# A change to a kernel

A Trainium2 kernel in raw Bass. Each change is traced through the code before it is run; then its result is given, and at the end why.

## The inputs

From the reference program:

~~~python
D_MODEL = 1024
BATCH = 1
SEQ = 1024
DEPTH = 1
DEC_BATCH = 8
DEC_SEQ = 1
PAST_LEN = 8192
PAGE_SIZE = 128
EPS = 1e-6
Q_BLOCK = 128
MLA_HEADS = 8
MLA_NOPE = 64
MLA_ROPE = 32
MLA_V = 64
Q_LORA = 256
KV_LORA = 128
ROPE_BASE = 10000.0
MLA_SCALE = (MLA_NOPE + MLA_ROPE) ** -0.5
DSA_HEADS = 8
DSA_HEAD_DIM = 64
DSA_SCALE = DSA_HEAD_DIM ** -0.5
IDX_HEADS = 8
IDX_DIM = 64
IDX_TOPK_MAX = 256
REL_BUCKETS = 32
REL_MAX_DIST = 128
N_EXPERTS = 64
TOP_K = 6
N_GROUPS = 8
TOPK_GROUPS = 4
D_EXPERT = 256
D_SHARED = 256
ROUTED_SCALE = 2.5
EXPERT_BLOCK = 128
MLA_OUT = MLA_HEADS * MLA_V
DSA_OUT = DSA_HEADS * DSA_HEAD_DIM
MIX_WIDTH = MLA_OUT + DSA_OUT
IN_SIZES = (Q_LORA, KV_LORA, MLA_ROPE, DSA_OUT, DSA_OUT, DSA_OUT, IDX_HEADS * IDX_DIM, IDX_DIM, IDX_HEADS)
D_IN = Q_LORA + KV_LORA + MLA_ROPE + 3 * DSA_OUT + IDX_HEADS * IDX_DIM + IDX_DIM + IDX_HEADS
kernel_name = 'hymba_mla_dsa_moe_adaln_step'
~~~

## The kernel

This version passes the check below. Parts that the changes do not touch are left out, as marked.

~~~python
import math
from contextlib import ExitStack
import numpy as np
import concourse.bass as bass
from concourse import mybir
F32 = mybir.dt.float32
I32 = mybir.dt.int32
U32 = mybir.dt.uint32
BF16 = mybir.dt.bfloat16
ALU = mybir.AluOpType
ACT = mybir.ActivationFunctionType
AX = mybir.AxisListType
RMAX = bass.bass_isa.ReduceOp.max
P = 128
D = 1024
KD = D // P
SEQ, NS, PAST, PAGE = 1024, 8, 8192, 128
NT = SEQ // P
NTOK = SEQ + NS
NPG = PAST // PAGE
EPS = 1e-6
H, NOPE, ROPE, VD = 8, 64, 32, 64
QK = NOPE + ROPE
QL, KVL, IDX = 256, 128, 64
# ... lines 25 to 28 left out
NE, TK, NG, TKG, DE = 64, 6, 8, 4, 256
# ... lines 30 to 35 left out
GRP = 64
NQ = -(-(NE + (NTOK * TK - NE) // GRP) // 4)
NQ += NQ % 2
NBLK = 2 * NQ
# ... lines 40 to 46 left out
def shape_constants():
# ... lines 48 to 100 left out
    at, cols, n = {}, [], 0
    for k, v in c.items():
        at[k] = (n, v.shape[1])
# ... lines 104 to 115 left out
def build(nc, T):
    root = ExitStack()
    with root:
        sem_cache = {}
        def sem(name):
            if name not in sem_cache:
                sem_cache[name] = nc.alloc_semaphore(name)
            return sem_cache[name]
        stage_name = [""]
        def alloc(ctx):
            def sb(name, shape, dt=F32):
                return ctx.enter_context(nc.sbuf_tensor(stage_name[0] + name, shape, dt))
            def ps(name, dt=F32):
                return ctx.enter_context(nc.psum_tensor(stage_name[0] + name, [P, 512], dt))
            return sb, ps
        sb, _ = alloc(root)
        K = sb("K", [P, CONST.shape[1]])
        G = {"K": K, "c": lambda k: K[:, CONST_AT[k][0]:CONST_AT[k][0] + CONST_AT[k][1]]}
        for n in ("Aa", "Ba", "Af", "Bf"):
            G[n] = sb(n, [P, KD, NC9])
        G["lg"] = sb("lg", [P, NT + 1, NE])
        G["gate"] = sb("gate", [P, NT + 1, TK])
        G["slot"] = sb("slot", [P, NT + 1, 8], I32)
        G["expert"] = sb("expert", [5, P], I32)
        G["loads"] = sb("loads", [1, 4 * NQ], I32)
        G["nblk"] = sb("nblk", [1, 2], I32)
        G["list"] = sb("list", [P, NBLK], I32)
# ... lines 143 to 145 left out
        G["thr"] = sb("sthr", [P, NS // 2])
        G["gpos"], G["grow"] = sb("gpos", [P, 16]), sb("grow", [P, 16], I32)
        for st in (stage_ada, stage_in, stage_index, stage_prompt, stage_out, stage_dispatch, stage_routed,
                   stage_combine):
            stage_name[0] = st.__name__[6:] + "_"
            if st is stage_ada:
# ... lines 152 to 157 stand in the diff
                st(nc, T, G, sem, *alloc(ctx))
# ... lines 159 to 164 stand in the diff
def serial(eng, s):
    n = [0]
    def link(ins):
        n[0] += 1
        ins.then_inc(s, 1)
        eng.wait_ge(s, n[0])
    return link
def stage_ada(nc, T, G, sem, sb, ps):
# ... lines 173 to 186 left out
    s_sc, s_cT, s_cTs, s_mm, s_mod, s_out, s_z = (sem("ada_" + n) for n in ("silu", "cT", "cTs", "mm", "mod", "out", "z"))
    s_tr, s_gt, s_v = sem("ada_tr"), sem("ada_gt"), sem("ada_v")
    with nc.Block() as block:
        @block.sync
        def _(sp):
# ... lines 192 to 196 left out
            for k in range(KD):
# ... lines 198 to 200 left out
                if k == 0:
                    sp.wait_ge(s_z, 1)
# ... lines 203 to 213 left out
        def _(act):
            act.wait_ge(s_c, 64)
            act.activation(sc[:, :], cs[:, :], ACT.Sigmoid).then_inc(s_sc, 1)
            act.wait_ge(s_w[(KD - 1) % NW], 16 * ((KD - 1) // NW + 1))
            for (a, b), s in zip(in_cols(), G["s_win"]):
                act.dma_start(G["Win"][:, :, a:b], T["w_in"][0, :, a:b].rearrange("(k p) n -> p k n", p=P)).then_inc(s, 16)
        @block.tensor
        def _(pe):
# ... lines 222 to 226 left out
            pe.transpose(pg[:, 0:2 * KD], gr[:, :], c("ident")[0:2 * KD, 0:2 * KD]).then_inc(s_gt, 1)
            pe.wait_ge(s_cTs, 1)
            pe.wait_ge(s_z, 1)
# ... lines 230 to 242 left out
        def _(dve):
# ... lines 244 to 247 left out
            dve.sem_inc(s_z, 1)
# ... lines 249 to 272 left out
def stage_in(nc, T, G, sem, sb, ps):
    c = G["c"]
    NTT = NT + 1
# ... lines 276 to 283 left out
    st, epst = sb("st", [P, 4, NTT]), sb("epst", [P, 1])
# ... lines 285 to 301 left out
    pA = pv
    cols = in_cols()
    s_ss, s_rs, s_xn, s_t, s_h, s_p, s_e, s_eps, s_b, s_w2, s_v = (
        sem("in_" + n) for n in ("ss", "rstd", "xn", "t", "h", "p", "evac", "eps", "b", "weights", "v"))
    s_x, s_wc, s_cs = sem("in_x"), G["s_win"], [sem("in_cs0"), sem("in_cs1")]
    s_o, s_qT, s_ckT, s_q, s_root, s_rooted, s_rows, s_tT, s_te, s_rd, s_vc = (
        sem("mx_" + n) for n in ("o", "qT", "ckT", "q", "root", "rooted", "rows", "tT", "te", "stored", "vm"))
    NROOT = 7
    xp, xs = T["x_prompt"][0], T["x_sample"].rearrange("b s d -> (b s) d")
    with nc.Block() as block:
# ... lines 312 to 365 left out
        def _(act):
            def norm_x(t):
# ... lines 368 to 373 left out
                act.activation(xn[t % 2][0:R, :], x[0:R, :], ACT.Square, accum_out=st[0:R, 0, t:t + 1]).then_inc(s_ss, 1)
                act.wait_ge(s_ss, t + 1)
                act.activation(st[0:R, 1, t:t + 1], st[0:R, 0, t:t + 1], ACT.Sqrt, scale=1.0 / D, bias=epst[0:R, 0:1]).then_inc(s_rs, 1)
                act.wait_ge(s_rs, 2 * t + 2)
                act.activation(xn[t % 2][0:R, :], x[0:R, :], ACT.Copy, scale=st[0:R, 2, t:t + 1]).then_inc(s_xn, 1)
            def roots(t, which):
                for j in which:
                    w, cnt = ((QL, 1), (KVL, 1), (ROPE, 1), (64, 16), (64, 8), (32, 8), (64, 8))[j]
# ... lines 382 to 437 left out
        def _(pe):
# ... lines 439 to 496 left out
            def low_rank_turn(t):
# ... lines 498 to 506 left out
                pe.transpose(pA[:, 256:256 + R], ckv[t % 2][0:R, :], I).then_inc(s_ckT, 1)
# ... lines 508 to 533 left out
        def _(dve):
            done = [0]
            def go(ins):
                done[0] += 1
                ins.then_inc(s_v, 1)
            def link(ins):
                go(ins)
                dve.wait_ge(s_v, done[0])
            n = [0]
            def norm(parts, src, cnt, w, R):
                s3 = sq[0:R, 0:cnt * w].rearrange("p (c w) -> p c w", c=cnt)
                link(dve.tensor_tensor(s3, src, src, ALU.mult))
                dve.tensor_reduce(r16[0:R, 0, 0:cnt], s3, AX.X, ALU.add).then_inc(s_root, 1)
# ... lines 547 to 553 left out
                dve.wait_ge(s_v, done[0])
# ... lines 555 to 564 left out
            def root_x(t):
                if t < NTT:
                    dve.wait_ge(s_rs, 2 * t + 1)
                    dve.reciprocal(st[0:R_[t], 2, t:t + 1], st[0:R_[t], 1, t:t + 1]).then_inc(s_rs, 1)
# ... lines 569 to 629 left out
def stage_prompt(nc, T, G, sem, sb, ps):
    FIRST = TOPK // P
    widths = [(i + 1) * P for i in range(NT)]
    at = [sum(widths[FIRST:i]) for i in range(NT)]
    U = sb("U", [P, sum(widths[FIRST:])])
    thr = sb("thrU", [P, NT - FIRST], I32)
    ctxw, sbw, _ = scoped(nc)
    with ctxw:
        W = sbw("W", [P, U.shape[1]], I32)
        ctx, sb1, ps1 = scoped(nc)
        with ctx:
            prompt_scores(nc, T, G, sem, sb1, ps1, U, W, FIRST, widths, at)
        ctx, sb1, ps1 = scoped(nc)
        with ctx:
            sample_mla(nc, T, G, sem, sb1, ps1, G["pagef"], W, thr, FIRST, widths, at)
    ctx, sb1, ps1 = scoped(nc)
    with ctx:
        attend(nc, T, G, sem, sb1, ps1, U, thr, FIRST, widths, at)
def bias_rows(T):
    return T["ysh"].rearrange("a b -> (a b)")[0:P * H * 384]
def prompt_scores(nc, T, G, sem, sb, ps, U, W, FIRST, widths, at):
# ... lines 651 to 660 left out
    s_k, s_wi, s_q, s_s, s_r, s_a, s_v, s_rel, s_bd, s_bv, s_bo, s_bt = (
# ... lines 662 to 664 left out
        def _(sp):
            sp.dma_start(kiT[:, :], T["tdT"][12, :, 0:SEQ]).then_inc(s_k, 16)
            for j in range(NSEL):
                i = FIRST + j
                if j >= 2:
                    sp.wait_ge(s_s, 4 * (j - 1))
                sp.wait_ge(s_q, 16 * j)
                sp.dma_start(qi[j % 2][:, :, :], T["tdT"][8:12, :, i * P:(i + 1) * P].rearrange("h d s -> d h s")).then_inc(s_q, 16)
                if j == 0:
                    sp.dma_start(wi[:, :, :], T["wi"][FIRST * P:SEQ, :].rearrange("(t p) h -> p t h", p=P)).then_inc(s_wi, 16)
                    sp.dma_start(rb[:, :], T["rel_bias"]).then_inc(s_rel, 16)
                    sp.dma_start(rb31[:, :], T["rel_bias"][NB_REL - 1:NB_REL, :].to_broadcast([NB_REL, H])).then_inc(s_rel, 16)
            sp.wait_ge(s_bv, 2)
            flat = T["score"].rearrange("a b -> (a b)")[0:H * 384]
            sp.dma_start(flat.rearrange("(h y) -> h y", h=H), vb[:, :]).then_inc(s_bo, 16)
            sp.wait_ge(s_bo, 16)
            sp.dma_start(bias_rows(T).rearrange("(p x) -> p x", p=P), flat.rearrange("(o x) -> o x", o=1).to_broadcast([P, H * 384])).then_inc(s_bt, 16)
            sp.wait_ge(s_bt, 16)
        @block.tensor
        def _(pe):
            pe.wait_ge(s_k, 16)
            for n in range(NPAIR):
                j, p = divmod(n, H // 2)
                if p == 0:
                    pe.wait_ge(s_q, 16 * (j + 1))
                if n >= 2:
                    pe.wait_ge(s_r, 2 * n - 2)
                w = widths[FIRST + j]
                for z in range(0, w, 512):
                    for a in range(2):
                        r = slice(64 * a, 64 * a + 64)
                        m = pe.matmul(pS[n % 2][a][z // 512][:, 0:min(512, w - z)], qi[j % 2][r, p, :], kiT[r, z:min(z + 512, w)],
                                      start=True, stop=True)
                m.then_inc(s_s, 1)
            pe.wait_ge(s_bd, 1)
            pe.wait_ge(s_r, 2 * NPAIR)
            pe.matmul(pS[0][0][0][0:H, 0:384], rb[:, :], c("rel_onehot")[0:NB_REL, :], start=True, stop=True).then_inc(s_bv, 1)
        @block.scalar
        def _(act):
            for n in range(NPAIR):
                w = widths[FIRST + n // 4]
                act.wait_ge(s_s, n + 1)
                for a in range(2):
                    h = 2 * n + a
                    if h >= 4:
                        act.wait_ge(s_a, h - 3)
                    for z in range(0, w, 512):
                        m = act.activation(rl[h % 4][:, z:min(z + 512, w)], pS[n % 2][a][z // 512][:, 0:min(512, w - z)],
                                           ACT.Relu, scale=IDX ** -0.5)
                    m.then_inc(s_r, 1)
            act.wait_ge(s_bv, 1)
            act.activation(vb[:, :], pS[0][0][0][0:H, 0:384], ACT.Copy).then_inc(s_bv, 1)
# ... lines 717 to 742 left out
def attend(nc, T, G, sem, sb, ps, U, thr, FIRST, widths, at):
# ... lines 744 to 758 left out
    eq, rank, ones = sb("eq", [P, SEQ]), sb("rank", [P, SEQ]), sb("onecol", [P, 1])
# ... lines 760 to 779 left out
    s_S, s_nm, s_P, s_T, s_evd, s_eva, s_O, s_on, s_row, s_mb, s_rs, s_mx, s_v, s_fin, s_bi = (sem("at_" + n) for n in names)
# ... lines 781 to 801 left out
    with nc.Block() as block:
# ... lines 803 to 862 left out
        def _(pe):
# ... lines 864 to 883 left out
            def turn(n):
                if n < NI:
                    pe.wait_ge(s_P, n + 1)
                for x in range(gfirst[n], gfirst[n + 1]):
                    a, b0, cnt, _ = groups[x]
# ... lines 889 to 943 left out
        def evac(eng, n, dve):
            for x in range(gfirst[n], gfirst[n + 1]):
                if on_dve[x] == dve:
                    a, b0, cnt, _ = groups[x]
# ... lines 948 to 1131 left out
def scoped(nc):
    ctx = ExitStack()
    def sb(name, shape, dt=F32):
        return ctx.enter_context(nc.sbuf_tensor(name, shape, dt))
    def ps(name, w=512):
        return ctx.enter_context(nc.psum_tensor(name, [P, w], F32))
    return ctx, sb, ps
def stage_index(nc, T, G, sem, sb, ps):
    c, pages, pagef, SD = G["c"], G["pages"], G["pagef"], G["SD"]
    NP2, NQ, NKI = NS // 2, 4, 8
    NG = NP2 * NQ
# ... lines 1143 to 1154 left out
    pT, pS, pZ = [ps(f"dT{i}") for i in range(4)], [ps("dS0"), ps("dS1")], [ps("dZ0"), ps("dZ1")]
    s_pg, s_q, s_idx, s_qt, s_qb, s_T, s_evd, s_eva, s_S, s_R, s_v, s_z, s_wx, s_wc, s_ws, s_sd = (
# ... lines 1157 to 1162 left out
        def _(sp):
            sp.dma_start(pages[:, :], T["page_table"].rearrange("(a b) p -> (b p) a", b=2), allow_slow_non_contiguous=True).then_inc(s_pg, 16)
            qi = T["p"][SEQ:NTOK, C_QI:C_QI + 512].rearrange("b (h d) -> b h d", h=H)
            for a in range(2):
                sp.dma_start(qr[:, :, a, :], qi).then_inc(s_q, 16)
            sp.dma_start(wf[:, :], T["wi"][SEQ:NTOK, :]).then_inc(s_q, 16)
            sp.dma_start(fk[:, :], fresh).then_inc(s_q, 16)
        @block.gpsimd
        def _(pool):
            pool.wait_ge(s_idx, 1)
            for g in range(NG):
                if g >= NKI:
                    pool.wait_ge(s_T, 4 * (g - NKI + 1))
                if g >= 4:
                    pool.wait_ge(s_k[(g - 4) % NKI], 16 * ((g - 4) // NKI + 1))
                pool.indirect_dma_start(out=KI[g % NKI][:, :, :].rearrange("p s d -> p (s d)"), out_offset=None, in_=idx_rows,
                                        in_offset=bass.IndirectOffsetOnAxis(ap=idx[:, g // NQ, g % NQ:g % NQ + 1], axis=0)).then_inc(s_k[g % NKI], 16)
# ... lines 1180 to 1229 left out
        def _(act):
            def evac(u):
                act.wait_ge(s_T, u + 1)
                if u >= 8:
                    act.wait_ge(s_S, (u - 8) // 4 + 1)
                act.activation(KT[u % 8][:, :], pT[u % 4][:, :], ACT.Copy).then_inc(s_eva, 1)
            evac(1)
            evac(3)
            for g in range(NG):
                if g + 1 < NG:
                    evac(4 * g + 5)
                    evac(4 * g + 7)
                act.wait_ge(s_S, g + 1)
                if g >= 2:
                    act.wait_ge(s_z, g - 1)
                act.activation(RL[g % 2][:, :], pS[g % 2][:, :], ACT.Relu, scale=IDX ** -0.5).then_inc(s_R, 1)
# ... lines 1246 to 1295 left out
def sample_mla(nc, T, G, sem, sb, ps, pagef, W, thr, FIRST, widths, at):
# ... lines 1297 to 1330 left out
    pO, pF, pD, pC = pN[:, 256:384], pN[:, 384:400], pN[:, 400:416], pN[:, 416:416 + NP2]
# ... lines 1332 to 1335 left out
     s_S, s_fin, s_mx, s_am, s_M, s_ex, s_pv, s_on, s_o2, s_tm, s_g, s_rr, s_ot, s_nc, s_or) = (sem("dm_" + n) for n in names)
# ... lines 1337 to 1368 left out
    NCG = 9 * NP2
    def slots_in(cg):
        return 16 if cg % 9 < 8 else 1
    first = [sum(slots_in(x) for x in range(cg)) for cg in range(NCG + 1)]
# ... lines 1373 to 1391 left out
    with nc.Block() as block:
        @block.sync
        def _(sp):
# ... lines 1395 to 1397 left out
            sp.dma_start(gkn[:, :], T["g_mla_kn"].to_broadcast([NS, NOPE])).then_inc(s_in, 16)
            for a in range(4):
                sp.dma_start(qr4[:, :, a, :], qsrc[:, :, NOPE:QK]).then_inc(s_in, 16)
            sp.wait_ge(s_z, 1)
# ... lines 1402 to 1419 left out
        def _(pool):
# ... lines 1421 to 1426 left out
            pool.sem_inc(s_z, 1)
            pool.wait_ge(s_idx, 1)
            def ropes(pr, j):
# ... lines 1430 to 1432 left out
                pool.indirect_dma_start(out=KC[rc % NKR][:, :, :].rearrange("p s d -> p (s d)"), out_offset=None, in_=kr_rows,
                                        in_offset=bass.IndirectOffsetOnAxis(ap=idx[:, pr, j:j + 1], axis=0)).then_inc(s_kr[rc % NKR], 16)
            def chunk(pr, j):
# ... lines 1436 to 1442 left out
                pool.indirect_dma_start(out=LC[(8 * pr + j) % NR][:, :, :].rearrange("p s d -> p (s d)"), out_offset=None, in_=lat_rows,
                                        in_offset=bass.IndirectOffsetOnAxis(ap=idx[:, pr, j:j + 1], axis=0)).then_inc(s_l[j], 16)
# ... lines 1445 to 1458 left out
        def _(pe):
            I8 = c("ident")[0:NS, 0:NS]
            pe.wait_ge(s_qt, 1)
            pe.wait_ge(s_in, 112)
# ... lines 1463 to 1474 left out
            def turn(u):
                if u >= len(uses):
                    return
                pr, ch, k, cnt = uses[u]
# ... lines 1479 to 1493 left out
            def products(u):
                pr, ch, k, cnt = uses[u]
# ... lines 1496 to 1525 left out
            def finish(pr, step):
                if step == 7:
                    pe.wait_ge(s_ex, 2 * (pr + 1))
# ... lines 1529 to 1553 left out
        def _(act):
# ... lines 1555 to 1565 left out
            def evac(u):
                if u >= len(uses):
                    return
                pr, ch, k, cnt = uses[u]
# ... lines 1570 to 1577 left out
                act.activation(LT[u % 3][0:r, 0:cnt * P], pT[0:r, 0:cnt * P], ACT.Copy).then_inc(s_ev, 1)
            def root(cg):
                n = slots_in(cg)
                act.wait_ge(s_red, first[cg + 1])
                act.activation(ssqc[cg % 2][:, 0:n, :], ssqc[cg % 2][:, 0:n, :], ACT.Sqrt, scale=1.0 / NOPE, bias=epst[:, 0:1]).then_inc(s_S, 1)
            def exps(pr):
# ... lines 1584 to 1586 left out
                for a in range(2):
                    r = slice(64 * a, 64 * a + 64)
                    act.activation(P16[r, :, 8 * a:8 * a + 8], num_[pr % 2][r, :, :], ACT.Exp).then_inc(s_ex, 1)
# ... lines 1590 to 1611 left out
        def _(dve):
            link = serial(dve, s_v)
            dve.wait_ge(s_in, 112)
# ... lines 1615 to 1729 left out
            def finish(pr, step):
# ... lines 1731 to 1747 left out
                elif step == 6:
                    dve.wait_ge(s_ex, 2 * (pr + 1))
# ... lines 1750 to 1798 left out
def stage_out(nc, T, G, sem, sb, ps):
# ... lines 1800 to 1803 left out
    gf = sb("gfr", [P, D])
# ... lines 1805 to 1810 left out
    junk, st, epst = sb("ojunk", [P, D]), sb("ost", [P, 3, NT + 1]), sb("oeps", [P, 1])
# ... lines 1812 to 1833 left out
    s_m, s_mt, s_mte, s_y, s_x1, s_ss, s_rt, s_h, s_ht, s_hte, s_r, s_lg, s_v, s_z, s_mi = (sem("ou_" + n) for n in names)
    s_in, s_xi, s_st = [sem("ou_i0"), sem("ou_i1")], [sem("ou_xi0"), sem("ou_xi1")], [sem("ou_s0"), sem("ou_s1")]
    s_w = [sem("ou_w0"), sem("ou_w1")]
    xp, xs = T["x_prompt"][0], T["x_sample"].rearrange("b s d -> (b s) d")
    with nc.Block() as block:
        @block.sync
        def _(sp):
            def constants():
                for j, n in ((2, "ga"), (3, "sf"), (4, "cf")):
                    sp.dma_start(mod[n][0][:, :], T["mod"][NS:NC9, j * D:(j + 1) * D].to_broadcast([P, D])).then_inc(s_m, 16)
                    sp.dma_start(mod[n][1][:, :], T["mod"][0:NS, j * D:(j + 1) * D]).then_inc(s_m, 16)
                sp.dma_start(gf[:, :], T["g_ffn_norm"].to_broadcast([P, D])).then_inc(s_m, 16)
                sp.dma_start(Wr[:, :, :], T["w_router"][0].rearrange("(k p) n -> p k n", p=P)).then_inc(s_m, 16)
# ... lines 1847 to 1856 left out
            for t, R in tiles():
                if t >= 2 and t < NT:
                    sp.wait_ge(s_y, 2 * (t - 1))
                if t < NT:
                    sp.dma_start(mT[t % 2][:, :, :], T["mixT"][:, t * P:(t + 1) * P].rearrange("(k p) s -> p k s", p=P)).then_inc(s_in[t % 2], 16)
# ... lines 1862 to 1880 left out
        def _(pool):
            def key(j):
                if j >= 4:
                    pool.wait_ge(s_sj, j - 3)
                pool.indirect_dma_start(out=KS[j % 4][:, :], out_offset=None, in_=k_rows,
                                        in_offset=bass.IndirectOffsetOnAxis(ap=grow[:, j:j + 1], axis=0)).then_inc(s_k[j], 16)
            def value(j):
                pool.indirect_dma_start(out=VS[j % 8][:, :], out_offset=None, in_=v_rows,
                                        in_offset=bass.IndirectOffsetOnAxis(ap=grow[:, j:j + 1], axis=0)).then_inc(s_vg[j // 8], 16)
# ... lines 1890 to 1902 left out
        def _(pe):
# ... lines 1904 to 1909 left out
            def out(t, R):
                if t < NT:
                    pe.wait_ge(s_in[t % 2], 16 * (t // 2 + 1))
# ... lines 1913 to 1936 left out
            def fresh_scores():
                pe.wait_ge(s_sf, 1)
                pe.matmul(pM[:, 64:128], c("ones")[0:NS, :], sfd[:, :, :].rearrange("b s h -> b (s h)"), start=True, stop=True).then_inc(s_sfp, 1)
# ... lines 1940 to 1974 left out
        def _(act):
# ... lines 1976 to 1988 left out
            act.wait_ge(s_z, 1)
            for t, R in tiles():
# ... lines 1991 to 1997 left out
                act.activation(junk[0:R, :], x1[0:R, t, :], ACT.Square, accum_out=st[0:R, 0, t:t + 1]).then_inc(s_ss, 1)
                act.wait_ge(s_ss, t + 1)
                act.activation(st[0:R, 1, t:t + 1], st[0:R, 0, t:t + 1], ACT.Sqrt, scale=1.0 / D, bias=epst[0:R, 0:1]).then_inc(s_rt, 1)
# ... lines 2001 to 2007 left out
        def _(dve):
            link = serial(dve, s_v)
            link(dve.memset(epst[:, :], EPS))
            dve.sem_inc(s_z, 1)
# ... lines 2012 to 2014 left out
            def relative_bias():
# ... lines 2016 to 2031 left out
                dve.tensor_tensor(sfd[:, :, :], sfr[:, :].unsqueeze(1).to_broadcast([NS, NS, H]),
                                  c("ident")[0:NS, 0:NS].unsqueeze(2).to_broadcast([NS, NS, H]), ALU.mult).then_inc(s_sf, 1)
# ... lines 2034 to 2049 left out
            def subtract_top():
# ... lines 2051 to 2054 left out
                dve.tensor_tensor(s4, s4, top[:, :, :].unsqueeze(2).to_broadcast([P, NS, 2, H]), ALU.subtract).then_inc(s_sub, 1)
# ... lines 2056 to 2072 left out
            dve.wait_ge(s_m, 128)
            A = mod["cf"]
            for a, R in ((0, P), (1, NS)):
                link(dve.scalar_tensor_tensor(out=A[a][0:R, :], in0=A[a][0:R, :], scalar=1.0, in1=gf[0:R, :], op0=ALU.add, op1=ALU.mult))
            for t, R in tiles():
# ... lines 2078 to 2094 left out
                if t:
                    dve.wait_ge(s_r, t)
                    dve.tensor_copy(lg[0:P, t - 1, :], pR[0:P, 0:NE]).then_inc(s_lg, 1)
                dve.wait_ge(s_rt, t + 1)
                link(dve.reciprocal(st[0:R, 2, t:t + 1], st[0:R, 1, t:t + 1]))
                link(dve.scalar_tensor_tensor(out=h2[t % 2][0:R, :], in0=x1[0:R, t, :], scalar=st[0:R, 2, t:t + 1], in1=A[a][0:R, :],
# ... lines 2101 to 2110 left out
                elif t == 5:
                    own(1)
                elif t == 6:
                    sample_rows()
            dve.wait_ge(s_r, NT + 1)
            dve.tensor_copy(lg[0:NS, NT, :], pR[0:NS, 0:NE]).then_inc(s_lg, 1)
def stage_dispatch(nc, T, G, sem, sb, ps):
# ... lines 2118 to 2127 stand in the diff
    reach, first = sb("greach", [P, 4]), sb("gfirst", [P, 4])
    cut, back, place, lane = sb("gcut", [P, 3]), sb("gback", [P, 1]), sb("gplace", [P, NTT, 8]), sb("glane", [P, NTT, 8])
# ... lines 2130 to 2139 stand in the diff
    sg, gu, av = ([sb(f"h{n}{i}", [P, w]) for i in range(2)] for n, w in (("sg", DE), ("gu", 2 * DE), ("av", DE)))
    pX, pG, pH, pY = ps("hT"), ps("hG"), ps("hA"), [ps("hO0"), ps("hO1")]
    s_hw, s_hxt, s_hxe, s_hgu, s_hsg, s_ha1, s_ha, s_hat, s_hate, s_hy, s_hye = (
# ... lines 2143 to 2150 stand in the diff
        @block.sync
        def _(sp):
            sp.dma_start(br[:, :], T["b_router"].to_broadcast([P, NE])).then_inc(s_in, 16)
            def load(m):
                if m >= 2:
                    sp.wait_ge(s_hxt, 2 * (m - 1))
                sp.dma_start(X[m % 2][:, :], T["h2"][m * P:(m + 1) * P, :]).then_inc(s_hx[m % 2], 16)
            load(0)
            sp.dma_start(WG[:, :, :], T["w_s_gu"][0].rearrange("(k p) n -> p k n", p=P)).then_inc(s_hw, 16)
            load(1)
            sp.dma_start(WD[:, :, :], T["w_s_down"][0].rearrange("(k p) n -> p k n", p=P)).then_inc(s_hwd, 16)
            sp.dma_start(gf[:, :], T["mod"][NS:NC9, 5 * D:6 * D].to_broadcast([P, D])).then_inc(s_hm, 16)
# ... lines 2163 to 2168 stand in the diff
            def take_x(m):
                if m < NTT:
                    for n in range(2):
                        act.wait_ge(s_hxt, 2 * m + n + 1)
                        if m >= 2:
                            act.wait_ge(s_hgu, m - 1)
                        act.activation(XT[m % 2][:, 4 * n:4 * n + 4, :], pX[:, :].rearrange("p (k r) -> p k r", k=4), ACT.Copy).then_inc(s_hxe, 1)
            def take_gu(m):
# ... lines 2177 to 2179 left out
                act.activation(sg[m % 2][:, :], pG[:, 0:DE], ACT.Sigmoid).then_inc(s_hsg, 1)
# ... lines 2181 to 2186 left out
            def take_y(m):
                if m >= 2:
                    act.wait_ge(s_hz, 2 * (m - 1))
                for n in range(2):
                    act.wait_ge(s_hy, 2 * m + n + 1)
                    act.activation(Y[m % 2][:, n * 512:(n + 1) * 512], pY[n][:, :], ACT.Copy).then_inc(s_hye, 1)
# ... lines 2193 to 2202 left out
        def _(pool):
            pool.wait_ge(s_hm, 32)
            def add_shared(m):
                R = P if m < NT else NS
                pool.wait_ge(s_hye, 2 * (m + 1))
                pool.tensor_tensor(Y[m % 2][0:R, :], Y[m % 2][0:R, :], gf[:, :] if m < NT else gfs[:, :], ALU.mult).then_inc(s_hz, 1)
                pool.wait_ge(s_hz, 2 * m + 1)
                pool.tensor_tensor(z[0:R, m, :], z[0:R, m, :], Y[m % 2][0:R, :], ALU.add).then_inc(s_hz, 1)
            for m in range(NTT):
                pool.wait_ge(s_hsg, 2 * m + 2)
                pool.tensor_tensor(sg[m % 2][:, :], sg[m % 2][:, :], gu[m % 2][:, 0:DE], ALU.mult).then_inc(s_ha1, 1)
                pool.wait_ge(s_ha1, m + 1)
# ... lines 2215 to 2223 stand in the diff
                if m >= NTT:
                    return
                if n == 0:
                    pe.wait_ge(s_hx[m % 2], 16 * (m // 2 + 1))
                if 2 * m + n:
                    pe.wait_ge(s_hxe, 2 * m + n)
                for k in range(4):
                    mm = pe.transpose(pX[:, k * P:(k + 1) * P], X[m % 2][:, (4 * n + k) * P:(4 * n + k + 1) * P], c("ident"))
                mm.then_inc(s_hxt, 1)
            def gate_up(m, n):
# ... lines 2234 to 2241 left out
                for k in range(4 * n, 4 * n + 4):
                    mm = pe.matmul(pG[:, :], XT[m % 2][:, k, :], WG[:, k, :], start=(k == 0), stop=(k == KD - 1))
                if n:
                    mm.then_inc(s_hgu, 1)
            def turn_a(m):
# ... lines 2247 to 2249 left out
                for k in range(2):
                    mm = pe.transpose(pH[:, k * P:(k + 1) * P], av[m % 2][:, k * P:(k + 1) * P], c("ident"))
                mm.then_inc(s_hat, 1)
            def down(m):
# ... lines 2254 to 2256 left out
                for n in range(2):
                    if m:
                        pe.wait_ge(s_hye, 2 * (m - 1) + n + 1)
                    for k in range(2):
                        mm = pe.matmul(pY[n][:, :], AT[m % 2][:, k, :], WD[:, k, n * 512:(n + 1) * 512], start=(k == 0), stop=(k == 1))
                    mm.then_inc(s_hy, 1)
            def counts():
                pe.wait_ge(s_sel, 1)
                for w, (p0, p1) in (("ones", (pA[:, :], pB)), ("before", (pC[:, :], pD))):
                    pe.matmul(p0, c(w), f(SEL)[:, 0:512], start=True, stop=True)
                    mm = pe.matmul(p1, c(w), f(SEL)[:, 512:W], start=True, stop=True)
# ... lines 2268 to 2274 stand in the diff
                        mm = pe.matmul(pL, A[t][:, k, :], B[t][:, k, :], start=(t == 0 and k == 0), stop=(t == NT and k == TK - 1))
                mm.then_inc(s_lt, 1)
            turn_x(0, 0)
            turn_x(0, 1)
            for m in range(NTT + 1):
                turn_x(m + 1, 0)
# ... lines 2281 to 2292 left out
        def _(dve):
            link = serial(dve, s_v)
            link(dve.memset(ones[:, :], 1.0))
            link(dve.tensor_scalar(tokf[:, :], c("iota")[:, 0:NTT], float(P), c("part"), ALU.mult, ALU.add))
            dve.wait_ge(s_in, 16)
            dve.wait_ge(s_sg, 1)
# ... lines 2299 to 2334 left out
            dve.sem_inc(s_sel, 1)
# ... lines 2336 to 2338 left out
            link(dve.tensor_tensor(GT[:, :, :], GT[:, :, :], sums[:, :].unsqueeze(2).to_broadcast(sh), ALU.mult))
            link(dve.tensor_scalar(GT[:, :, :], GT[:, :, :], ROUTED_SCALE, None, ALU.mult))
            dve.wait_ge(s_cnt, 1)
            link(dve.tensor_copy(f(tot)[:, 0:512], pA[:, :]))
            link(dve.tensor_copy(f(tot)[:, 512:W], pB))
            link(dve.tensor_copy(f(pre)[:, 0:512], pC[:, :]))
            link(dve.tensor_copy(f(pre)[:, 512:W], pD))
            link(dve.memset(car[:, 0, :], 0.0))
            for t in range(1, NTT):
                link(dve.tensor_tensor(car[:, t, :], car[:, t - 1, :], tot[:, t - 1, :], ALU.add))
            link(dve.tensor_tensor(nb[:, :], car[:, NTT - 1, :], tot[:, NTT - 1, :], ALU.add))
            link(dve.tensor_scalar(nbi[:, :], nb[:, :], float(GRP - 1), None, ALU.add))
            link(dve.tensor_scalar(nbi[:, :], nbi[:, :], 6, None, ALU.arith_shift_right))
            link(dve.tensor_copy(nb[:, :], nbi[:, :]))
            link(dve.tensor_tensor_scan(be[:, :], ones[:, :], nb[:, :], 0.0, ALU.mult, ALU.add))
            link(dve.tensor_scalar(nqi[:, :], be[:, NE - 1:NE], 3.0, None, ALU.add))
            link(dve.tensor_scalar(nqi[:, :], nqi[:, :], 2, None, ALU.arith_shift_right))
            link(dve.tensor_copy(nq[:, :], nqi[:, :]))
            for v in range(4):
                link(dve.tensor_scalar(reach[:, v:v + 1], nq[:, :], float(v), c("part"), ALU.mult, ALU.add))
# ... lines 2359 to 2365 stand in the diff
            link(dve.tensor_tensor(nb[:, :], be[:, :], nb[:, :], ALU.subtract))
            link(dve.tensor_scalar(nb[:, :], nb[:, :], float(GRP), 1.0, ALU.mult, ALU.add))
            link(dve.tensor_tensor(SV[:, :, :], pre[:, :, :], car[:, :, :], ALU.add))
            link(dve.tensor_tensor(SV[:, :, :], SV[:, :, :], nb[:, :].unsqueeze(1).to_broadcast(sh), ALU.add))
            link(dve.tensor_tensor(SV[:, :, :], SV[:, :, :], SEL[:, :, :], ALU.mult))
            for t in range(NTT):
                link(dve.max(slotf[:, t, :], SV[:, t, :]))
# ... lines 2373 to 2377 left out
            link(dve.tensor_tensor(slot[:, :, :], slot[:, :, :], part[:, :, :], ALU.subtract))
# ... lines 2379 to 2386 left out
            link(dve.tensor_copy(posf[:, :, :], part[:, :, :]))
            link(dve.tensor_scalar(part[:, :, :], slot[:, :, :], 7, None, ALU.arith_shift_right))
            link(dve.tensor_copy(blkf[:, :, :], part[:, :, :]))
            for t in range(NTT):
                dve.tensor_tensor(A[t][:, :, :], c("iota").unsqueeze(1).to_broadcast([P, TK, P]),
                                  posf[:, t, 0:TK].unsqueeze(2).to_broadcast([P, TK, P]), ALU.is_equal)
# ... lines 2393 to 2398 stand in the diff
                link(dve.tensor_reduce(G["gate"][:, :, k], S2[:, :, :], AX.X, ALU.add))
# ... lines 2400 to 2418 stand in the diff
    sg = [sb(f"{pre}sg{i}", [P, DE]) for i in range(2)]
    av = [sb(f"{pre}av{i}", [P, DE]) for i in range(2)]
    AT = [sb(f"{pre}AT{i}", [P, 2, P]) for i in range(2)]
    Y = [sb(f"{pre}Y{i}", [P, D]) for i in range(2)]
    ix = [sb(f"{pre}ix{i}", [P, 1], I32) for i in range(4)]
    pX, pG, pA, pY = [ps(pre + "pX0"), ps(pre + "pX1")], [ps(pre + "pG0"), ps(pre + "pG1")], ps(pre + "pA"), [ps(pre + "pY0"), ps(pre + "pY1")]
    names = ("ix", "xt", "xe", "gu", "sg", "a1", "a", "at", "ate", "y", "ye", "k")
# ... lines 2426 to 2432 stand in the diff
        with eng.Fori(0, NQ // 2) as i:
            for q in range(2):
                with eng.If(i * 2 + q < used):
                    pair(i, q)
    with nc.Block() as block:
        @block.sync
        def _(sp):
            def weights(i, j):
# ... lines 2441 to 2452 stand in the diff
            def gather(i, q):
                for u in range(2):
                    b = 2 * q + u
                    pool.wait_ge(s_xt, (i * 4 + b) * 2 + 1)
                    pool.tensor_copy(ix[b][:, :], G["list"][:, bass.ds(i * 4 + b, 1)]).then_inc(s_ix, 1)
                    pool.wait_ge(s_ix, i * 4 + b + 1)
                    pool.sem_inc(s_k, 1)
                    pool.indirect_dma_start(out=X[b][:, :], out_offset=None, in_=T["h2"],
                                            in_offset=bass.IndirectOffsetOnAxis(ap=ix[b][:, 0:1], axis=0)).then_inc(s_x[b], 16)
            run(pool, gather)
# ... lines 2463 to 2520 left out
        def _(act):
# ... lines 2522 to 2525 left out
            def pair(i, q):
                n0 = i * 4 + 2 * q
                def sigmoid(u):
                    act.wait_ge(s_gu, n0 + u + 1 + GU0)
                    act.wait_ge(s_a1, n0 + 1)
                    act.activation(sg[u][:, :], pG[u][:, 0:DE], ACT.Sigmoid).then_inc(s_sg, 1)
                def take_a(u):
                    act.wait_ge(s_at, n0 + u + 1 + 1)
                    act.wait_ge(s_y, n0 * 2 + Y0)
                    act.activation(AT[u][:, :, :], pA[:, 0:2 * P].rearrange("p (k r) -> p k r", k=2), ACT.Copy).then_inc(s_ate, 1)
                def take_y(u, n):
# ... lines 2537 to 2539 left out
                    act.activation(Y[u][:, n * 512:(n + 1) * 512], pY[n][:, :], ACT.Copy).then_inc(s_ye, 1)
# ... lines 2541 to 2548 left out
                for u in range(2):
                    act.wait_ge(s_ye, (n0 + u) * 2 + 2 + 2)
                    act.dma_start(out.rearrange("(t p) d -> t p d", p=P)[bass.ds(n0 + u, 1)].rearrange("a p d -> p (a d)"),
                                  Y[u][:, :]).then_inc(s_st[u], 16)
            run(act, pair)
        @block.vector
        def _(dve):
            dve.sem_inc(s_xe, 2)
            dve.sem_inc(s_a1, 1)
            dve.sem_inc(s_a, 1)
            def pair(i, q):
                n0 = i * 4 + 2 * q
                for u in range(2):
                    for n in range(2):
                        dve.wait_ge(s_xt, (n0 + u) * 2 + n + 1 + XT0)
                        dve.wait_ge(s_gu, n0 + u - 2 + 1 + GU0)
                        dve.tensor_copy(XT[u][:, 4 * n:4 * n + 4, :], pX[n][:, :].rearrange("p (k r) -> p k r", k=4)).then_inc(s_xe, 1)
                for u in range(2):
                    dve.wait_ge(s_sg, n0 + u + 1)
                    dve.tensor_tensor(sg[u][:, :], sg[u][:, :], pG[u][:, 0:DE], ALU.mult).then_inc(s_a1, 1)
                    dve.wait_ge(s_a1, n0 + u + 1 + 1)
                    dve.wait_ge(s_at, n0 + 1)
                    dve.tensor_tensor(av[u][:, :], sg[u][:, :], pG[u][:, DE:2 * DE], ALU.mult).then_inc(s_a, 1)
            run(dve, pair)
    with nc.Block() as block:
        @block.sync
        def _(sp):
            pairs = sp.value_load(G["nblk"][0:1, 0:1], min_val=1, max_val=NQ)
            for u in range(2):
                sp.wait_ge(s_st[u], pairs * 16 + 16)
            sp.sem_inc(s_z, 1)
def stage_combine(nc, T, G, sem, sb, ps):
# ... lines 2581 to 2587 left out
    gf, gfs = sb("cgf", [P, D]), sb("cgfs", [NS, D])
    pS = [[ps(f"cS{i}{n}") for n in range(2)] for i in range(2)]
    s_m, s_v, s_w, s_p, s_t, s_a, s_z, s_o = (sem("cb_" + n) for n in ("m", "v", "w", "p", "t", "a", "z", "o"))
    s_ev, s_ep = [sem(f"cb_ev{i}") for i in range(NE_)], [sem(f"cb_ep{i}") for i in range(NE_)]
    y_p, y_s = T["o0"][0], T["o1"].rearrange("b s d -> (b s) d")
    with nc.Block() as block:
        @block.sync
        def _(sp):
            sp.dma_start(gf[:, :], T["mod"][NS:NC9, 5 * D:6 * D].to_broadcast([P, D])).then_inc(s_m, 16)
            sp.dma_start(gfs[:, :], T["mod"][0:NS, 5 * D:6 * D]).then_inc(s_m, 16)
            for t, R in tiles():
                sp.wait_ge(s_z, t + 1)
                sp.dma_start(token_rows(y_p, y_s, t), z[0:R, t, :]).then_inc(s_o, 16)
            sp.wait_ge(s_o, 16 * (NT + 1))
        @block.gpsimd
        def _(pool):
            for t, R in tiles():
                if t >= NE_:
                    pool.wait_ge(s_p, t - NE_ + 1)
                    pool.wait_ge(s_a, t - NE_ + 1)
                for k in list(range(NV, TK)) + list(range(NV)):
                    pool.indirect_dma_start(out=E[t % NE_][0:R, k, :], out_offset=None, in_=T["yblk"],
                                            in_offset=bass.IndirectOffsetOnAxis(ap=G["slot"][0:R, t, k:k + 1], axis=0)
                                            ).then_inc((s_ev if k < NV else s_ep)[t % NE_], 16)
        @block.scalar
        def _(act):
            for t, R in tiles():
                if t >= 2:
                    act.wait_ge(s_p, t - 1)
                for k in range(NV, TK):
                    a = act.activation(W[t % 2][0:R, k - NV, 0:R], c("ident")[0:R, 0:R], ACT.Copy, scale=G["gate"][0:R, t, k:k + 1])
                a.then_inc(s_w, 1)
        @block.tensor
        def _(pe):
            for t, R in tiles():
                pe.wait_ge(s_w, t + 1)
                pe.wait_ge(s_ep[t % NE_], 16 * (TK - NV) * (t // NE_ + 1))
                if t >= 2:
                    pe.wait_ge(s_t, t - 1)
                for n in range(2):
                    for k in range(NV, TK):
                        m = pe.matmul(pS[t % 2][n][0:R, :], W[t % 2][0:R, k - NV, 0:R], E[t % NE_][0:R, k, n * 512:(n + 1) * 512],
                                      start=(k == NV), stop=(k == TK - 1))
                m.then_inc(s_p, 1)
        @block.vector
        def _(dve):
            link = serial(dve, s_v)
            dve.wait_ge(s_m, 32)
            for t, R in tiles():
                a = acc[t % 2][0:R, :]
                dve.wait_ge(s_ev[t % NE_], 16 * NV * (t // NE_ + 1))
                link(dve.tensor_scalar(a, E[t % NE_][0:R, 0, :], G["gate"][0:R, t, 0:1], None, ALU.mult))
                dve.scalar_tensor_tensor(out=a, in0=E[t % NE_][0:R, 1, :], scalar=G["gate"][0:R, t, 1:2], in1=a,
                                         op0=ALU.mult, op1=ALU.add).then_inc(s_a, 1)
                dve.wait_ge(s_a, t + 1)
                dve.wait_ge(s_p, t + 1)
                for n in range(2):
                    m = dve.tensor_tensor(a[:, n * 512:(n + 1) * 512], a[:, n * 512:(n + 1) * 512], pS[t % 2][n][0:R, :], ALU.add)
                    if n == 0:
                        link(m)
                m.then_inc(s_t, 1)
                dve.wait_ge(s_t, t + 1)
                link(dve.tensor_tensor(a, a, gf[:, :] if t < NT else gfs[:, :], ALU.mult))
                dve.tensor_tensor(z[0:R, t, :], z[0:R, t, :], a, ALU.add).then_inc(s_z, 1)
# ... lines 2652 to 2665 left out
    arrays, T = {}, {}
# ... lines 2667 to 2669 left out
        T[name] = nc.dram_tensor(f"in_{name}", a.shape, mybir.dt.from_np(a.dtype), kind="ExternalInput").ap()
# ... lines 2671 to 2675 left out
        T[name] = nc.dram_tensor(f"s_{name}", shape, F32).ap()
# ... lines 2677 to 2681 left out
~~~

## The check

Each version is built for the chip and then run in the instruction-level simulator with its race detector on. The run must end, and the outputs must be finite and agree with the reference within bounds. A version can fail by a data race, a semaphore race, a deadlock, NaN or inf, wrong values, a read of memory that it has not written, or a refusal by the build. The simulator fills memory that was never written with NaN and refuses most reads of bytes that still belong to an earlier tile.

## Change 1, to the kernel above

~~~diff
--- before.py
+++ after.py
@@ -152,6 +152,10 @@
                 weights_in = root.enter_context(ExitStack())
                 G["Win"] = alloc(weights_in)[0]("Win", [P, KD, D_IN])
                 G["s_win"] = [nc.alloc_semaphore(f"win{g}") for g in range(len(in_cols()))]
+            if st is stage_dispatch:
+                weights_ex = root.enter_context(ExitStack())
+                G["ex_WG"] = [alloc(weights_ex)[0](f"exWG{i}", [P, KD, 2 * DE]) for i in range(4)]
+                G["s_wg"] = [nc.alloc_semaphore(f"wg_first{i}") for i in range(4)]
             if st is stage_out:
                 G["z"] = sb("z", [P, NT + 1, D])
             with ExitStack() as ctx:
@@ -159,6 +163,9 @@
             if st is stage_in:
                 weights_in.close()
                 nc.clear_and_free_semaphores(G["s_win"])
+            if st is stage_routed:
+                weights_ex.close()
+                nc.clear_and_free_semaphores(G["s_wg"])
             nc.clear_and_free_semaphores(list(sem_cache.values()))
             nc.all_engine_barrier()
             sem_cache.clear()
@@ -2118,10 +2125,14 @@
     c, lg = G["c"], G["lg"]
     NTT = NT + 1
     sh = [P, NTT, NE]
-    SC, BI, S1, S2, SEL, GT, SV = (sb("g" + n, sh) for n in ("SC", "BI", "S1", "S2", "SEL", "GT", "SV"))
-    br, ones, tot, car, pre = sb("gbr", [P, NE]), sb("gone", [P, NE]), sb("gtot", sh), sb("gcar", sh), sb("gpre", sh)
+    lent = [w[:, :, :].rearrange("p k n -> p (k n)") for w in G["ex_WG"]]
+    def borrow(v, at, n, a):
+        return lent[v][:, at:at + n].rearrange("p (a b) -> p a b", a=a)
+    S2, SEL, GT, SV = (sb("g" + n, sh) for n in ("S2", "SEL", "GT", "SV"))
+    SC, BI, S1, tot, car, pre = (borrow(2, NTT * NE * x, NTT * NE, NTT) for x in range(6))
+    br, ones = sb("gbr", [P, NE]), sb("gone", [P, NE])
     m1, m2, cn, gr = (sb("g" + n, [P, NTT, NG]) for n in ("m1", "m2", "cn", "gr"))
-    pw, pe2 = sb("gpw", [P, NTT, NG, NG]), sb("gpe", [P, NTT, NG, NG])
+    pw, pe2 = (lent[v][:, z:z + NTT * NG * NG].rearrange("p (t a b) -> p t a b", t=NTT, a=NG) for v, z in ((2, 6 * NTT * NE), (3, 7 * TK * NBLK)))
     top, need, sums = sb("gtop", [P, NTT, 8]), sb("gneed", [P, NTT]), sb("gsum", [P, NTT])
     nb, nbi, be = sb("gnb", [P, NE]), sb("gnbi", [P, NE], I32), sb("gbe", [P, NE])
     eb, nq, nqi = sb("geb", [P, 5]), sb("gnq", [P, 1]), sb("gnqi", [P, 1], I32)
@@ -2130,10 +2141,10 @@
     tokf = sb("gtokf", [P, NTT])
     slotf, posf, blkf = (sb("g" + n, [P, NTT, 8]) for n in ("slotf", "posf", "blkf"))
     slot, part = sb("gslot", [P, NTT, 8], I32), sb("gpart", [P, NTT, 8], I32)
-    A = [sb(f"gA{i}", [P, TK, P]) for i in range(NTT)]
-    B = [sb(f"gB{i}", [P, TK, NBLK]) for i in range(NTT)]
+    A = [borrow(i // 5, TK * P * (i % 5), TK * P, TK) for i in range(NTT)]
+    B = [borrow(1, 4 * TK * P + TK * NBLK * i, TK * NBLK, TK) if i < 2 else borrow(3, TK * NBLK * (i - 2), TK * NBLK, TK) for i in range(NTT)]
     pA, pC, pZ = (ps(f"g{n}") for n in "ACZ")
-    pB, pD, pE, pL = pZ[:, 0:64], pZ[:, 64:128], pZ[:, 128:256], pZ[:, 256:256 + NBLK]
+    pB, pD, pE, pL = pZ[:, 0:64], pZ[:, 64:128], pA[:, 0:P], pZ[:, 256:256 + NBLK]
     WG, WD = sb("hWG", [P, KD, 2 * DE]), sb("hWD", [P, 2, D])
     X, Y = [sb(f"hX{i}", [P, D]) for i in range(2)], [sb(f"hY{i}", [P, D]) for i in range(2)]
     XT, AT = [sb(f"hXT{i}", [P, KD, P]) for i in range(2)], [sb(f"hAT{i}", [P, 2, P]) for i in range(2)]
@@ -2143,8 +2154,8 @@
         sem("hs_" + n) for n in ("w", "xt", "xe", "gu", "sg", "a1", "a", "at", "ate", "y", "ye"))
     s_hwd, s_hx, s_hm, s_hz = sem("hs_wd"), [sem("hs_x0"), sem("hs_x1")], sem("hs_gf"), sem("hs_z")
     z, gf, gfs = G["z"], sb("hgf", [P, D]), sb("hgfs", [NS, D])
-    names = ("in", "v", "sg", "sel", "cnt", "eb", "AB", "lt", "m")
-    s_in, s_v, s_sg, s_sel, s_cnt, s_eb, s_AB, s_lt, s_m = (sem("gd_" + n) for n in names)
+    names = ("in", "v", "sg", "sel", "cnt", "eb", "AB", "lt", "m", "et", "ex")
+    s_in, s_v, s_sg, s_sel, s_cnt, s_eb, s_AB, s_lt, s_m, s_et, s_ex = (sem("gd_" + n) for n in names)
     W = NTT * NE
     f = lambda a: a[:, :, :].rearrange("p t e -> p (t e)")
     with nc.Block() as block:
@@ -2163,6 +2174,15 @@
             sp.dma_start(gfs[:, :], T["mod"][0:NS, 5 * D:6 * D]).then_inc(s_hm, 16)
             for m in range(2, NTT):
                 load(m)
+            sp.wait_ge(s_ex, 1)
+            for v in range(4):
+                sp.dma_start(G["loads"][0:1, v * NQ:(v + 1) * NQ], G["expert"][v:v + 1, 0:NQ]).then_inc(s_m, 16)
+            sp.dma_start(G["nblk"][0:1, 0:1], G["expert"][4:5, 0:1]).then_inc(s_m, 16)
+            sp.wait_ge(s_m, 80)
+            expert = [sp.value_load(G["loads"][0:1, v * NQ:v * NQ + 1], min_val=0, max_val=NE - 1) for v in range(4)]
+            sp.wait_ge(s_lt, 1)
+            for v in range(4):
+                sp.dma_start(G["ex_WG"][v][:, :, :], T["w_e_gu"][0, bass.ds(expert[v], 1)].rearrange("a (k p) n -> p (a k) n", p=P)).then_inc(G["s_wg"][v], 16)
         @block.scalar
         def _(act):
             act.activation(SC[:, :, :], lg[:, :, :], ACT.Sigmoid).then_inc(s_sg, 1)
@@ -2215,9 +2235,8 @@
                 if m >= 2:
                     pool.wait_ge(s_hat, m - 1)
                 pool.tensor_tensor(av[m % 2][:, :], sg[m % 2][:, :], gu[m % 2][:, DE:2 * DE], ALU.mult).then_inc(s_ha, 1)
-                if m:
+                if m and m < NT:
                     add_shared(m - 1)
-            add_shared(NT)
         @block.tensor
         def _(pe):
             def turn_x(m, n):
@@ -2268,7 +2287,7 @@
                 mm.then_inc(s_cnt, 1)
             def lists():
                 pe.wait_ge(s_eb, 1)
-                pe.transpose(pE[0:5, :], eb[:, :], c("ident"))
+                pe.transpose(pE[0:5, :], eb[:, :], c("ident")).then_inc(s_et, 1)
                 for t in range(NTT):
                     pe.wait_ge(s_AB, t + 1)
                     for k in range(TK):
@@ -2359,7 +2378,8 @@
                 link(dve.tensor_scalar(S1[:, 0, :], be[:, :], reach[:, v:v + 1], 0.0, ALU.is_le, ALU.add, accum_out=eb[:, v:v + 1]))
                 link(dve.tensor_scalar(S1[:, 0, :], be[:, :], reach[:, v:v + 1], 0.0, ALU.is_equal, ALU.add, accum_out=first[:, v:v + 1]))
             link(dve.tensor_scalar(eb[:, 0:4], eb[:, 0:4], float(NE - 1), None, ALU.min))
-            link(dve.tensor_scalar(first[:, :], first[:, :], c("row0"), 1.0, ALU.max, ALU.min))
+            link(dve.tensor_scalar(first[:, :], first[:, :], 1.0, c("row0"), ALU.min, ALU.subtract))
+            link(dve.tensor_scalar(first[:, :], first[:, :], 0.0, None, ALU.max))
             link(dve.scalar_tensor_tensor(out=eb[:, 0:4], in0=first[:, :], scalar=float(NE), in1=eb[:, 0:4], op0=ALU.mult, op1=ALU.add))
             link(dve.tensor_copy(eb[:, 4:5], nq[:, :]))
             dve.sem_inc(s_eb, 1)
@@ -2393,6 +2413,8 @@
                 for k in range(TK):
                     m = dve.tensor_scalar(B[t][:, k, :], c("iota")[:, 0:NBLK], blkf[:, t, k:k + 1], tokf[:, t:t + 1], ALU.is_equal, ALU.mult)
                 m.then_inc(s_AB, 1)
+            dve.wait_ge(s_et, 1)
+            dve.tensor_copy(G["expert"][:, :], pE[0:5, :]).then_inc(s_ex, 1)
             for k in range(TK):
                 link(dve.tensor_tensor(S2[:, :, :], SV[:, :, :], slotf[:, :, k:k + 1].to_broadcast(sh), ALU.is_equal))
                 link(dve.tensor_tensor(S2[:, :, :], S2[:, :, :], GT[:, :, :], ALU.mult))
@@ -2400,19 +2422,16 @@
             link(dve.tensor_scalar(place[:, :, :], place[:, :, :], 0.0, None, ALU.max))
             link(dve.tensor_copy(G["slot"][:, :, :], place[:, :, :]))
             dve.wait_ge(s_lt, 1)
-            link(dve.tensor_copy(G["expert"][:, :], pE[0:5, :]))
             link(dve.tensor_copy(G["list"][:, :], pL))
-    with nc.Block() as block:
-        @block.sync
-        def _(sp):
-            for v in range(4):
-                sp.dma_start(G["loads"][0:1, v * NQ:(v + 1) * NQ], G["expert"][v:v + 1, 0:NQ]).then_inc(s_m, 16)
-            sp.dma_start(G["nblk"][0:1, 0:1], G["expert"][4:5, 0:1]).then_inc(s_m, 16)
-            sp.wait_ge(s_m, 80)
+            for m in (NT - 1, NT):
+                R = P if m < NT else NS
+                dve.wait_ge(s_hye, 2 * (m + 1))
+                link(dve.tensor_tensor(Y[m % 2][0:R, :], Y[m % 2][0:R, :], gf[:, :] if m < NT else gfs[:, :], ALU.mult))
+                link(dve.tensor_tensor(z[0:R, m, :], z[0:R, m, :], Y[m % 2][0:R, :], ALU.add))
 def stage_routed(nc, T, G, sem, sb, ps):
     c, pre = G["c"], "ex_"
     GU0, Y0, XT0 = 4, 7, 7
-    WG = [sb(f"{pre}WG{i}", [P, KD, 2 * DE]) for i in range(4)]
+    WG = G["ex_WG"]
     WD = [sb(f"{pre}WD{i}", [P, 2, D]) for i in range(4)]
     X = [sb(f"{pre}X{i}", [P, D]) for i in range(4)]
     XT = [sb(f"{pre}XT{i}", [P, KD, P]) for i in range(2)]
@@ -2426,7 +2445,7 @@
     s_ix, s_xt, s_xe, s_gu, s_sg, s_a1, s_a, s_at, s_ate, s_y, s_ye, s_k = (sem(pre + n) for n in names)
     s_w, s_wd, s_x = ([sem(f"{pre}{n}{i}") for i in range(4)] for n in ("w", "wd", "x"))
     s_st = [sem(f"{pre}st{i}") for i in range(2)]
-    s_z = sem(pre + "z")
+    s_z, s_wd0 = sem(pre + "z"), [sem(f"{pre}wd_first{i}") for i in range(4)]
     out = T["yblk"]
     def run(eng, pair):
         used = eng.value_load(G["nblk"][0:1, 0:1], min_val=0, max_val=NQ)
@@ -2441,12 +2460,17 @@
                 load = [sp.value_load(G["loads"][0:1, bass.ds(i * 2 + (v * NQ + j), 1)], min_val=0, max_val=2 * NE - 1) for v in range(4)]
                 for v in range(4):
                     sp.wait_ge(s_gu, i * 4 + (2 * j + v // 2 + 3))
+                    sp.wait_ge(G["s_wg"][v], 16)
                     sp.dma_start(WG[v][:, :, :], T["w_e_gu"][0, bass.ds(load[v] % NE, 1)].rearrange("a (k p) n -> p (a k) n", p=P),
                                  cond=load[v] >= NE, bounds_check="skip_entire_dma").then_inc(s_w[v], 16)
                 for v in range(4):
                     sp.wait_ge(s_y, i * 8 + (4 * j + 2 * (v // 2) + 5))
+                    sp.wait_ge(s_wd0[v], 16)
                     sp.dma_start(WD[v][:, :, :], T["w_e_down"][0, bass.ds(load[v] % NE, 1)].rearrange("a (k p) n -> p (a k) n", p=P),
                                  cond=load[v] >= NE, bounds_check="skip_entire_dma").then_inc(s_wd[v], 16)
+            expert = [sp.value_load(G["loads"][0:1, v * NQ:v * NQ + 1], min_val=0, max_val=NE - 1) for v in range(4)]
+            for v in range(4):
+                sp.dma_start(WD[v][:, :, :], T["w_e_down"][0, bass.ds(expert[v], 1)].rearrange("a (k p) n -> p (a k) n", p=P)).then_inc(s_wd0[v], 16)
             run(sp, weights)
         @block.gpsimd
         def _(pool):
~~~

### Trace

**Step 1. The hunks, in order.**
- Root: four `exWG{i}` [P, 8, 512] fp32 and four semaphores `s_wg`, opened before dispatch and closed after routed.
- Dispatch allocations: SC, BI, S1, tot, car, pre, pw, pe2, A and B become views of `exWG`; `pE` moves from bank pZ to bank pA.
- Semaphores `s_et` and `s_ex` are added.
- SP: fills `loads` and `nblk`, reads four experts, issues four loads into `ex_WG`.
- Pool: drops `add_shared` for tiles 7 and 8.
- PE: the `pE` transpose increments `s_et`.
- DVE: new `first` formula, early `expert` copy, tiles 7 and 8 of the shared add.
- The second dispatch Block is removed.
- Routed: WG is `G["ex_WG"]`; first WD loads go on `s_wd0`; SP waits are added.

**Step 2. Constants and views.** NTOK is 1032 and (6192 − 64)//64 is 95, so NQ = ceil(159/4) = 40 and NBLK = 80. A lent row is 8·512 = 4096 elements.
- View 2: six pieces of 9·64 = 576 end at 3456; `pw` takes 576 more, to 4032.
- View 0: A[0..4], 5·768 = 3840.
- View 1: A[5..8] end at 3072; B[0], B[1] add 480 each, to 4032.
- View 3: B[2..8], 7·480 = 3360; `pe2` from 3360 to 3936.

No two overlap and none exceeds 4096.

**Step 3. Space.** Removed: 6·2304 + 2·2304 + 9·3072 + 9·1920 = 63,360 bytes. Added: 65,536. Growth is 2,176 bytes per partition in dispatch; routed holds the same four WG. K's width and lines 143 to 145 are left out, so the total cannot be formed. The printed large tensors come to roughly 190 KiB or less, against about 208 KiB usable per the Trainium skill's SBUF page. `weights_ex` opens before `ctx` and closes after it, in stack order.

**Step 4. Can the early WG load overwrite a view still in use?** SP does `sp.wait_ge(s_lt, 1)` before the four DMAs. `mm.then_inc(s_lt, 1)` sits on the last matmul of `lists`, after `s_AB` up to 9, so PE has read every A and B; the skill's TensorE page has matmuls complete in program order. The DVE uses of SC to pre precede the A writes through linked operations, hence precede `s_AB`. ACT's Sigmoid into SC is behind `s_sg`. After `s_lt`, DVE may still be in the gate loop: it touches S2, SV, slotf, GT and `gate`, then `place`, `slot`, `list`. S2, SEL, GT and SV were kept as own tensors. No lent view is read after the load.

**Step 5. Does pE in bank pA clash?** `counts` writes pA; DVE copies pA to `tot` in a link, before `dve.sem_inc(s_eb, 1)`. PE transposes only after `s_eb`. DVE then reads `pE[0:5, :]` after `s_et`, while PE writes `pL` in bank pZ. Those are different banks. pB and pD were copied out before `s_eb`, and `pL`'s first matmul has `start=True`.

**Step 6. Deadlock through s_et?** DVE raises all nine `s_AB` before `dve.wait_ge(s_et, 1)`. PE needs only `s_eb` for the transpose. The place of `lists()` in PE's loop is left out, but the printed shared-expert steps around it wait on SP, ACT and Pool, none on a later DVE instruction. SP's `load(8)` waits `s_hxt` 14, from PE's turn 6. SP's tail then waits `s_ex`, with nothing queued behind it that PE needs.

**Step 7. Are the experts in range?** `value_load` demands 0 to 63 at column 0, where a flag would add 64. Column 0 is row 0 of `eb`. The new value is max(min(first, 1) − row0, 0). The definition of `row0` is left out; the old use as a forced flag means it is at least 1 at row 0, which gives 0 there. With 0 elsewhere, a count of 2 becomes 1 as before. The value is `min(eb, 63)`. The operands are an immediate and a [P, 1] pointer, both legal on the vector engine. `s_m` reaches 5·16 = 80 and is awaited before the reads.

**Step 8. The moved shared add.** Pool handles m−1 for m = 1..7, tiles 0 to 6, so `s_hz` ends at 14. `take_y(8)` waits 2·7 = 14 and `take_y(7)` waits 12; both are met. DVE waits `s_hye` 16, then 18, raised by ACT alone. Y[1] for tile 7 was released by Pool's tile 5 (`s_hz` 12) and Y[0] for tile 8 by tile 6 (14). Does DVE read `gf` without waiting `s_hm`? It does not wait directly, but `pool.wait_ge(s_hm, 32)` precedes every `s_hz`, ACT's `take_y(7)` waits `s_hz` 12, and only then does `s_hye` reach 16. The chain orders `gf` and `gfs`. Tiles of `z` are disjoint between Pool and DVE.

**Step 9. The removed Block.** Its waits were the end of the previous Block, which ordered `expert` for SP, and `s_m` 80. The first is replaced by `s_ex`, raised by the copy itself; the second is kept. The WG loads may still fly at the stage's end, but `s_wg` is outside `sem_cache`, so the clear there does not touch it, and the lent memory outlives `ctx`.

**Step 10. Routed.** PE's waits on `s_w` and `s_wd` are in left-out, unchanged lines. The first conditional DMA now has load < 64 and is skipped; later skipped trips in the earlier version already needed the increment from a skipped DMA. SP waits `s_wg[v]` 16 and `s_wd0[v]` 16 before issuing those DMAs, so `s_w` and `s_wd` cannot rise before the first weights land. Each first-load semaphore receives exactly one DMA, so 16 is full completion. Repeated waits on 16 stay true. `nblk` is at least 1, so trip 0 always runs and consumes all eight before the clear after the stage. Later reloads into WG still wait `s_gu`.

**Step 11. Weighing.** No fault was found. The riskiest access is the WG load over the borrowed views, closed by `sp.wait_ge(s_lt, 1)`; next is DVE's read of `gf`, closed through `s_hz` and `s_hye`. Space and SP register use stay unconfirmed. The version is expected to pass.

Verdict before the run: it passes the check (chance of passing: 84 in 100).

### Result

The version passed the check. It also gave the right result on a Trainium2 chip.

## Why change 1 passed

A near version failed with a semaphore race:

~~~text
SemaphoreRace: DVE (I-21613) increments semaphore 124:hs_z from 14 to 15 and is not ordered after Pool (I-20877)'s wait for it >= 13, which can be met by Pool (I-20875) (incremented it to 13) and also by this update: on hardware the wait may pass after either.
~~~

From that version to this one:

~~~diff
--- before.py
+++ after.py
@@ -2379,6 +2379,6 @@
                 link(dve.tensor_scalar(S1[:, 0, :], be[:, :], reach[:, v:v + 1], 0.0, ALU.is_equal, ALU.add, accum_out=first[:, v:v + 1]))
             link(dve.tensor_scalar(eb[:, 0:4], eb[:, 0:4], float(NE - 1), None, ALU.min))
-            link(dve.tensor_scalar(first[:, :], first[:, :], c("row0"), 0.0, ALU.subtract, ALU.max))
-            link(dve.tensor_scalar(first[:, :], first[:, :], 1.0, None, ALU.min))
+            link(dve.tensor_scalar(first[:, :], first[:, :], 1.0, c("row0"), ALU.min, ALU.subtract))
+            link(dve.tensor_scalar(first[:, :], first[:, :], 0.0, None, ALU.max))
             link(dve.scalar_tensor_tensor(out=eb[:, 0:4], in0=first[:, :], scalar=float(NE), in1=eb[:, 0:4], op0=ALU.mult, op1=ALU.add))
             link(dve.tensor_copy(eb[:, 4:5], nq[:, :]))
@@ -2427,7 +2427,6 @@
                 R = P if m < NT else NS
                 dve.wait_ge(s_hye, 2 * (m + 1))
-                dve.tensor_tensor(Y[m % 2][0:R, :], Y[m % 2][0:R, :], gf[:, :] if m < NT else gfs[:, :], ALU.mult).then_inc(s_hz, 1)
-                dve.wait_ge(s_hz, 2 * m + 1)
-                dve.tensor_tensor(z[0:R, m, :], z[0:R, m, :], Y[m % 2][0:R, :], ALU.add).then_inc(s_hz, 1)
+                link(dve.tensor_tensor(Y[m % 2][0:R, :], Y[m % 2][0:R, :], gf[:, :] if m < NT else gfs[:, :], ALU.mult))
+                link(dve.tensor_tensor(z[0:R, m, :], z[0:R, m, :], Y[m % 2][0:R, :], ALU.add))
 def stage_routed(nc, T, G, sem, sb, ps):
     c, pre = G["c"], "ex_"
~~~

The place most easily broken is the shared add of tiles 7 and 8, moved to the vector engine while Pool still counts tiles 0 to 6 on `s_hz`.

The vector engine starts tile 7 on `dve.wait_ge(s_hye, 2 * (m + 1))`, that is 16. ACT raises that after `act.wait_ge(s_hz, 2 * (m - 1))`, only 12. So at that moment Pool may still be inside tile 6, before its `pool.wait_ge(s_hz, 2 * m + 1)`, a wait for 13.

In the near version the tile 7 multiply ended in `.then_inc(s_hz, 1)`. The message names this: the vector increment 14 to 15 is unordered with Pool's wait for 13, which either increment can meet. Pool could then add `Y[0]` into `z` before its own multiply had landed; that consequence is not run.

Here both vector operations go through `link`, which counts `s_v`, so Pool alone raises `s_hz`, to 14. The diff's other hunk reorders the arithmetic on `first`; it does not touch `s_hz`, and the message does not concern it. The rule comes from the message: a wait must not be reachable by an increment that it does not count and that is ordered neither after it nor after the increments it counts.

The borrowed buffers hold by `sp.wait_ge(s_lt, 1)` ahead of the weight loads.

The trace in hindsight. The forecast was right. Step 8 comes nearest: it counts Pool's tiles to 14 and gets ACT's waits of 12 and 14 right. It never asks who else may raise `s_hz`, nor credits `link` for keeping the vector engine off it, so the riskiest point closes only by implication.

Recounted and true: 63,360 bytes removed, 65,536 added, view ends 4032, 3840, 4032 and 3936, `s_m` at 80.

Step 3's total of about 190 KiB and step 7's value of `row0` are guesses; steps 6 and 10 lean on left-out tensor-engine lines. The pass settles space, the expert range and the absence of a deadlock for this run.

To carry over. When the last trips of a loop move to another engine, check that its increments do not go on the old engine's semaphore unless they are ordered, for every wait there that they could meet, after that wait or after the increments it counts. Here the start condition allowed 12 while Pool still had to wait for 13.
